# A change to a kernel

A Trainium2 kernel in Tile for eight cores. Each change is traced through the code before it is run; then its result is given, and at the end why.

## The inputs

From the reference program:

~~~python
D_MODEL = 1024
BATCH = 1
SEQ = 1024
DEPTH = 2
N_MIXERS = 2
HEAD_DIM = 64
N_HEADS = D_MODEL // HEAD_DIM
Q_BLOCK = 128
CONV_WIDTH = 31
CONV_INNER = D_MODEL
FFN_DIM = 2816
FFN_CONV_WIDTH = 3
EPS = 1e-6
N_A = (DEPTH + 1) // 2
N_B = DEPTH // 2
kernel_name = "fox_conformer_convffn_hybrid"
_drawn_inputs = setup_float32
def setup_float32(seed: int = 0) -> dict:
    key = jax.random.key(0)
    ks = iter(jax.random.split(key, 32))
    D, H, C, F = D_MODEL, N_HEADS, CONV_INNER, FFN_DIM
    out_scale = (2 * DEPTH) ** -0.5
    def nrm(shape, scale):
        return jax.random.normal(next(ks), shape, jnp.float32) * scale
    def gain(shape):
        return 1.0 + nrm(shape, 0.02)
    x = jax.random.normal(next(ks), (BATCH, SEQ, D), jnp.float32)
    fg_base = jnp.linspace(0.0, 4.0, H, dtype=jnp.float32)
    return {
        "x": x,
        "fox_norm_g": gain((N_A, D)),
        "fox_w_in": nrm((N_A, D, 3 * D + H), D ** -0.5),
        "fox_b_f": fg_base[None, :] + nrm((N_A, H), 0.1),
        "fox_q_g": gain((N_A, H, HEAD_DIM)),
        "fox_k_g": gain((N_A, H, HEAD_DIM)),
        "fox_w_o": nrm((N_A, D, D), D ** -0.5 * out_scale),
        "conv_norm_g": gain((N_B, D)),
        "conv_w_pw1": nrm((N_B, D, 2 * C), D ** -0.5),
        "conv_b_pw1": nrm((N_B, 2 * C), 0.02),
        "conv_w_dw": nrm((N_B, CONV_WIDTH, C), CONV_WIDTH ** -0.5),
        "conv_b_dw": nrm((N_B, C), 0.02),
        "conv_ln_g": gain((N_B, C)),
        "conv_w_pw2": nrm((N_B, C, D), C ** -0.5 * out_scale),
        "conv_b_pw2": nrm((N_B, D), 0.02),
        "ffn_norm_g": gain((DEPTH, D)),
        "ffn_w_up": nrm((DEPTH, D, 2 * F), D ** -0.5),
        "ffn_w_dw": nrm((DEPTH, FFN_CONV_WIDTH, 2 * F), FFN_CONV_WIDTH ** -0.5),
        "ffn_b_dw": nrm((DEPTH, 2 * F), 0.02),
        "ffn_w_down": nrm((DEPTH, F, D), F ** -0.5 * out_scale),
    }
def setup_float32(seed=0):
    import zlib
    import numpy as np
    out = dict(_drawn_inputs(seed))
    spreads = {}
    factors = {'fox_norm_g': 7.938,
     'fox_q_g': 8.0,
     'fox_k_g': 8.0,
     'conv_norm_g': 42.18,
     'conv_b_pw1': 40.837,
     'conv_b_dw': 38.148,
     'conv_ln_g': 62.578,
     'conv_b_pw2': 22.042,
     'ffn_norm_g': 4.776,
     'ffn_b_dw': 5.086}
    for name, (base, spread) in spreads.items():
        noise = np.random.default_rng([zlib.crc32(name.encode()), seed]).standard_normal(out[name].shape)
        drawn = base * np.exp(spread * noise) if base else spread * noise
        out[name] = __import__('jax').numpy.asarray(drawn.astype(out[name].dtype))
    for name, factor in factors.items():
        out[name] = (out[name] * factor).astype(out[name].dtype)
    return out
def setup_inputs():
    return {k: jnp.asarray(v).astype(jnp.bfloat16) for k, v in setup_float32(0).items()}
~~~

## The kernel

This version passes the check below. Parts that the changes do not touch are left out, as marked.

~~~python
from concourse import mybir
import concourse.bass as bass
from concourse.replica_groups import get_cc_xor_peer_info
from concourse.masks import make_identity, make_upper_triangular, make_causal_mask
D = mybir.dt
BF = D.bfloat16
F = D.float32
FR = D.float32r
A = mybir.ActivationFunctionType
O = mybir.AluOpType
X = mybir.AxisListType.X
EPS = 1e-6
ALL = [list(range(8))]
AX = ("core_a", "core_b", "hbm")
CW = (128, 128, 96)
def input_shard_spec():
    return {
        "fox_q_g": (None, AX, None),
        "fox_k_g": (None, AX, None),
        "fox_b_f": (None, AX),
        "conv_w_dw": (None, None, AX),
        "conv_b_dw": (None, AX),
    }
def kernel(tc, ins, outs):
# ... lines 25 to 29 left out
    def act_table(i):
        return act.add_instruction(mybir.InstLoadActFuncSet(
            name=nc.get_next_instruction_name(), act_func_set_id=i, ins=[], outs=[]))
    act_table(6)
    with tc.sbuf_pool(name="per", bufs=1) as per, tc.sbuf_pool(name="wts", bufs=1) as wts:
        idb = per.tile([128, 128], BF, name="idb")
        make_identity(nc, idb[:])
        idf = per.tile([128, 128], F, name="idf")
        make_identity(nc, idf[:])
        idr = per.tile([128, 128], FR, name="idr")
        dve.tensor_copy(idr[:], idf[:])
        onesf = per.tile([128, 128], F, name="onesf")
        dve.memset(onesf[:], 1.0)
        onesr = per.tile([128, 128], FR, name="onesr")
        dve.tensor_copy(onesr[:], onesf[:])
        onesb = per.tile([128, 1], BF, name="onesb")
        dve.memset(onesb[:], 1.0)
        dumb = per.tile([128, 512], BF, name="dumb")
        dve.memset(dumb[:], 0.0)
        def warm(bank, n, rhs=None, cols=512):
            for _ in range(n):
                pe.matmul(bank, lhsT=idb[:] if rhs is not None else dumb[:, 0:128],
                          rhs=dumb[:, 0:cols] if rhs is None else rhs, start=True, stop=True, skip_group_check=True)
        mhalf = per.tile([128, 8], F, name="mhalf")
        dve.memset(mhalf[:], -0.5)
        mask = per.tile([128, 128], BF, name="mask")
        make_causal_mask(nc, mask[:], -1e30)
        trif = per.tile([128, 128], F, name="trif")
        make_upper_triangular(nc, trif[:], 1.0)
        trir = per.tile([128, 128], FR, name="trir")
        dve.tensor_copy(trir[:], trif[:])
        xres = per.tile([128, 8, 128], F, name="xres")
        V1T = per.tile([128, 40], F, name="V1T")
        V2T = per.tile([128, 3], F, name="V2T")
        wq = per.tile([128, 32], F, name="wq")
        epsc = per.tile([128, 1], F, name="epsc")
        dve.memset(epsc[:], EPS)
        F2T = per.tile([128, 4, 3, 4], F, name="F2T")
        hb2 = per.tile([128, 1], F, name="hb2")
        oT = per.tile([128, 8, 128], BF, name="oT")
        with tc.sbuf_pool(name="p1", bufs=1, reuse_waits="tile") as p1, \
                tc.psum_pool(name="ps1", bufs=1, reuse_waits="tile") as ps:
            xb = [p1.tile([128, 1024], BF, name=f"xb{j}") for j in range(8)]
            gr = p1.tile([8, 128], BF, name="gr")
            win = p1.tile([128, 8, 386], BF, name="win")
            row = p1.tile([1, 264], BF, name="row")
            wv = ins["fox_w_in"][0].rearrange("(k p) n -> p k n", p=128)
            xown = p1.tile([128, 1024], BF, name="xown")
# ... lines 78 to 94 left out
            wo = wts.tile([128, 8, 1024], BF, name="wo")
# ... lines 96 to 98 left out
            def load_up(l, gate=None):
                t = wts.tile([128, 2, 8, 352], BF, name=f"up{l}", tag="up")
                if gate is not None:
                    dve.tensor_copy(t[0:1, :, 0:8:4, 0], gate[0:1, 0:2, 0:2])
                wu = ins["ffn_w_up"][l].rearrange("(k p) n -> p k n", p=128)
                for g in range(2):
                    for k in range(0, 8, 4):
                        sp.dma_start(out=t[:, g, k:k + 4, :],
                                     in_=wu[:, k:k + 4, bass.ds(pid * 352 + g * 2816, 352)])
                return t
            def wd_tiles(l):
                return [wts.tile([128, n, 1024], BF, name=f"wd{l}{c}", tag=f"wd{c}") for c, n in enumerate((8, 8, 4, 2))]
            def load_wd(l, ts, parts, gate=None):
                wv_ = ins["ffn_w_down"][l].rearrange("(r c) d -> c r d", r=8)
                for c, r0, r1 in parts:
# ... lines 114 to 126 left out
            V1 = p1.tile([40, 128], BF, name="V1")
# ... lines 128 to 130 left out
            Wr = p1.tile([32, 128], BF, name="Wr")
# ... lines 132 to 138 left out
            V2 = p1.tile([3, 128], BF, name="V2")
# ... lines 140 to 142 left out
            F2 = p1.tile([4, 4, 352], BF, name="F2")
# ... lines 144 to 151 left out
            pw1 = wts.tile([128, 2, 8, 128], BF, name="pw1")
# ... lines 153 to 155 left out
            gT = p1.tile([128, 8], F, name="gT")
            W = p1.tile([128, 8, 386], FR, name="W")
            gg = p1.tile([128, 130], F, name="gg")
            QT = p1.tile([66, 2, 1024], FR, name="QT")
            KT = p1.tile([66, 2, 1024], FR, name="KT")
            vS = p1.tile([128, 8, 128], BF, name="vS")
            fl = p1.tile([128, 8, 2], F, name="fl")
            hl = p1.tile([128, 8, 2, 2], FR, name="hl")
            qs = [p1.tile([128, 2, 66], F, name=f"qs{j}") for j in range(3)]
            for t in qs:
                dve.memset(t[:, :, 64:66], 1.0)
            ks = p1.tile([128, 8, 2, 66], F, name="ks")
            b1 = p1.tile([128, 8], F, name="b1")
            rsx = p1.tile([128, 8], F, name="rsx")
            xT, tps, pps, pqs, sqs_, rrs, tqs = {}, {}, {}, {}, {}, {}, {}
            def pT(j):
                t = [ps.tile([128, 8, 128], BF, name="tp", tag="sm", bufs=4) for _ in range(2)]
                for k in range(8):
                    pe.transpose(t[k // 4][:, k % 4, :], xb[j][:, k * 128:(k + 1) * 128], idb[:])
                tps[j] = t
                xT[j] = p1.tile([128, 8, 128], FR, name="xT", bufs=3)
            def dT(j):
                dve.tensor_copy(xT[j][:, 0:4, :], tps[j][0][:, 0:4, :])
            def aT(j):
                act.copy(xT[j][:, 4:8, :], tps[j][1][:, 0:4, :])
            def pPP(j):
                pp = ps.tile([128, 1024], F, name="pp", tag="big", bufs=2)
                for k in range(8):
                    pe.matmul(pp[:, 0:386], lhsT=xT[j][:, k, :], rhs=W[:, k, :], start=(k == 0), stop=(k == 7))
                pps[j] = pp
            def aPQ(j):
                pqs[j] = p1.tile([128, 386], F, name="pq", bufs=3)
                act.copy(pqs[j][:], pps[j][:, 0:386])
            def gSQ(j):
                sqs_[j] = p1.tile([128, 4, 64], F, name="sq", bufs=2)
                pq = pqs[j]
                pool.tensor_tensor(sqs_[j][:].rearrange("p a b -> p (a b)"), pq[:, 0:256], pq[:, 0:256], O.mult)
            def dSS(j):
                rrs[j] = p1.tile([128, 4], F, name="rr", bufs=3)
                dve.reduce_sum(rrs[j][:], sqs_[j][:], axis=X)
            def aRR(j):
                act.activation(rrs[j][:], rrs[j][:], A.Ln, scale=1.0 / 64, bias=b1[:, j:j + 1])
                act.activation(rrs[j][:], rrs[j][:], A.Exp, scale=-0.5)
            def dQS(j):
                pq, rr, q_ = pqs[j], rrs[j], qs[j % 3]
                for h in range(2):
                    dve.scalar_tensor_tensor(q_[:, h, 0:64], pq[:, h * 64:h * 64 + 64], rr[:, h:h + 1],
                                             gg[:, h * 64:h * 64 + 64], O.mult, O.mult)
                dve.scalar_tensor_tensor(fl[:, j, :], pq[:, 384:386], rsx[:, j:j + 1], gg[:, 128:130], O.mult, O.add)
            def gKS(j):
                for h in range(2):
                    pool.tensor_scalar(ks[:, j, h, 0:64], pqs[j][:, 128 + h * 64:192 + h * 64],
                                       rrs[j][:, 2 + h:3 + h], None, O.mult)
            def aVS(j):
                act.activation(vS[:, j, :], pqs[j][:, 256:384], A.Copy, scale=rsx[:, j:j + 1])
            def pTQ(j):
                t = ps.tile([128, 512], F, name="tq", tag="sm", bufs=4)
                if j >= 6:
                    warm(t[:, 256:512], 7, cols=256)
                for h in range(2):
                    pe.transpose(t[0:66, h * 128:h * 128 + 128], qs[j % 3][:, h, :], idf[:])
                tqs[j] = t
            def aQT(j):
                act.copy(QT[:, :, j * 128:(j + 1) * 128], tqs[j][0:66, 0:256].rearrange("p (h t) -> p h t", h=2))
            ch = {}
            def cD1(g):
                f_ = fl[:, g * 4:g * 4 + 4, :]
                nm = p1.tile([128, 4, 2], F, name="nm", bufs=2)
                na = p1.tile([128, 4, 2], F, name="na", bufs=2)
                dve.tensor_scalar(nm[:], f_, 0.0, None, O.min)
                dve.scalar_tensor_tensor(na[:], nm[:], 2.0, f_, O.mult, O.subtract)
                ch[g] = (nm, na)
            def cA2(g):
                nm, na = ch[g]
                act.activation(na[:], na[:], A.Exp)
                act.activation(na[:], na[:], A.Ln, bias=1.0)
            def cD3(g):
                nm, na = ch[g]
                L = p1.tile([128, 4, 2], F, name="L", bufs=2)
                dve.tensor_tensor(L[:], na[:], nm[:], O.subtract)
                g4 = slice(4 * g, 4 * g + 4)
                dve.tensor_copy(hl[:, g4, 0, :], L[:])
                dve.tensor_tensor(hl[:, g4, 1, :], L[:], hl[:, g4, 0, :].bitcast(F), O.subtract)
            def cPm(g, pc, prev, first):
                for jp in prev:
                    a0 = max(0, jp + 1 - 4 * g)
                    pe.matmul(pc[:, 4 * a0:16].rearrange("p (a b) -> p a b", b=4), lhsT=onesr[:],
                              rhs=hl[:, jp].rearrange("p b c -> p (b c)").unsqueeze(1).to_broadcast([128, 4 - a0, 4]),
                              start=(first and jp == prev[0]), stop=(jp == 4 * g + 2), skip_group_check=True)
            def cP0(g):
                pcs[g] = ps.tile([128, 512], F, name="pc", tag="sm", bufs=4)
                if g:
                    cPm(g, pcs[g], list(range(4 * g)), True)
            pcs = {}
            def cP4(g):
                g4 = slice(4 * g, 4 * g + 4)
                if g not in pcs:
                    cP0(g)
                pc = pcs[g]
                pe.matmul(pc[:, 0:16], lhsT=trir[:], rhs=hl[:, g4].rearrange("p a b c -> p (a b c)"),
                          start=(g == 0), stop=False, skip_group_check=True)
                cPm(g, pc, list(range(4 * g, 4 * g + 3)), False)
                ch[g] = pc
            def cD5(g):
                pc = ch[g]
                g4 = slice(4 * g, 4 * g + 4)
                cu = p1.tile([128, 4, 2], F, name="cu", bufs=2)
                dve.reduce_sum(cu[:], pc[:, 0:16].rearrange("p (j s h) -> p j h s", s=2, h=2), axis=X)
                cb = p1.tile([128, 4, 2], BF, name="cb", bufs=2)
                dve.tensor_copy(cb[:], cu[:])
                dve.tensor_copy(ks[:, g4, :, 64], cb[:])
                dve.tensor_tensor(ks[:, g4, :, 65], cu[:], cb[:], O.subtract)
            tks = {}
            def pTK(j):
                t = ps.tile([128, 512], F, name="tk", tag="sm", bufs=4)
                if j == 3:
                    warm(t[:, 256:512], 5, cols=256)
                for h in range(2):
                    pe.transpose(t[0:66, h * 128:h * 128 + 128], ks[:, j, h, :], idf[:])
                tks[j] = t
            def aKT(j):
                act.copy(KT[:, :, j * 128:(j + 1) * 128], tks[j][0:66, 0:256].rearrange("p (h t) -> p h t", h=2))
# ... lines 278 to 280 left out
            def pS(i, h):
                n = (i + 1) * 128
                S = ps.tile([128, 1024], F, name="S", tag="big", bufs=2)
                for c0 in range(0, n, 512):
                    c1 = min(n, c0 + 512)
                    pe.matmul(S[:, c0:c1], lhsT=QT[:, h, i * 128:(i + 1) * 128], rhs=KT[:, h, c0:c1],
                              start=True, stop=c1 < n, skip_group_check=True)
                pe.matmul(S[:, n - 128:n], lhsT=idb[:], rhs=mask[:], start=False, stop=True, skip_group_check=True)
                Ss[i, h] = S
            def dM(i, h):
                n = (i + 1) * 128
                m = p1.tile([128, 3], F, name="m", bufs=6)
                dve.reduce_max(m[:, 0:1], Ss[i, h][:, 0:n], axis=X, negate=True)
                st[i, h] = [m, None, None, None]
            def aE(i, h):
                n = (i + 1) * 128
                P = p1.tile([128, 1024], BF, name="P", bufs=4)
                m = st[i, h][0]
                le[0] = act.activation(P[:, 0:n], Ss.pop((i, h))[:, 0:n], A.Exp, bias=m[:, 0:1], scale=1.0,
                                       accum_out=m[:, 1:2])
                st[i, h][1] = P
            def pPT(i, h):
                t = ps.tile([128, 8, 128], BF, name="pt", tag="sm", bufs=4)
                for k in range(i + 1):
                    pe.transpose(t[:, k, :], st[i, h][1][:, k * 128:(k + 1) * 128], idb[:])
                st[i, h][2] = t
            def cPT(i, h):
                t = st[i, h][2]
                PT = p1.tile([128, 8, 128], BF, name="PT", bufs=3)
                (act.copy if (h == 0 and i >= 5) else dve.tensor_copy)(PT[:, 0:i + 1, :], t[:, 0:i + 1, :])
                m = st[i, h][0]
                dve.reciprocal(m[:, 2:3], m[:, 1:2])
                st[i, h][3] = PT
            pvs = {}
            def pV(i, h):
                PT = st[i, h][3]
                t = ps.tile([128, 512], F, name="pv", tag="sm", bufs=4)
                if 0 < i < 4:
                    warm(t[:, 64:512], (0, 3, 1, 1)[i], cols=448)
                for k in range(i + 1):
                    pe.matmul(t[:, 0:64], lhsT=PT[:, k, :], rhs=vS[:, k, h * 64:h * 64 + 64],
                              start=(k == 0), stop=(k == i))
                pvs[i, h] = t
            ob = {}
            def aOb(i, h):
                if h == 0:
                    ob[i] = p1.tile([128, 128], BF, name="ob", bufs=3)
                act.activation(ob[i][:, h * 64:h * 64 + 64], pvs.pop((i, h))[:, 0:64], A.Copy,
                               scale=st[i, h][0][:, 2:3])
            def aO(i):
                t2 = ps.tile([128, 8, 128], BF, name="ot", tag="sm", bufs=4)
                pe.transpose(t2[:, 0, :], ob[i][:], idb[:])
                dve.tensor_copy(oT[:, i, :], t2[:, 0, :])
            units = [(i, h) for i in (1, 2, 3, 4, 5, 6, 7, 0) for h in range(2)]
            U = len(units)
# ... lines 336 to 350 left out
            def vecs():
                t = ps.tile([128, 8, 128], BF, name="tv", tag="sm", bufs=4)
# ... lines 353 to 366 left out
                t = ps.tile([128, 8, 128], BF, name="tx", tag="sm", bufs=4)
# ... lines 368 to 370 left out
            def ggs():
                rowf = p1.tile([1, 132], F, name="rowf")
                dve.scalar_tensor_tensor(rowf[:, 0:128], row[:, 0:128], 0.125, row[:, 128:256], O.mult, O.mult)
                dve.tensor_copy(rowf[:, 128:130], row[:, 256:258])
                pg = ps.tile([128, 512], F, name="pg", tag="sm", bufs=4)
                pe.matmul(pg[:, 0:130], lhsT=onesf[0:1, :], rhs=rowf[:, 0:130], start=True, stop=True)
                dve.tensor_copy(gg[:], pg[:, 0:130])
            E = mybir.EngineType
            jk = p1.tile([128, 1024], BF, name="jk")
            sso = p1.tile([128, 1], F, name="sso")
            ssA = p1.tile([128, 8, 1], F, name="ssA")
            ssv = ssA[:].rearrange("p a b -> p (a b)")
            def wsc(k):
                if k >= 4 and k % 2:
                    act.activation(W[:, k, :], win[:, k, :], A.Copy, scale=gT[:, k:k + 1])
                else:
                    dve.tensor_scalar(W[:, k, :], win[:, k, :], gT[:, k:k + 1], None, O.mult)
            with tc.manual_schedule(engines={E.PE, E.Activation, E.DVE}):
                dm = ps.tile([128, 1024], F, name="dm", tag="big", bufs=2)
                warm(dm[:, 0:512], 9)
                tp = ps.tile([128, 8, 128], BF, name="tp", tag="sm", bufs=4)
# ... lines 392 to 496 left out
        tc.add_manual_dep(tl.ins, le[0].ins.name,
                          mybir.DependencyInfo(mybir.DependencyClass.NoSync, mybir.DependencyReason.DATA), reason="table")
        with tc.sbuf_pool(name="p2", bufs=1, reuse_waits="tile") as p2, \
                tc.psum_pool(name="ps2", bufs=1, reuse_waits="tile") as ps:
            def peer(arm, r, x):
                return get_cc_xor_peer_info(arm.logical - arm.logical % 8 + r, x, node_id_4=arm.node_id_4)
            def bank(nm):
                return ps.tile([128, 512], F, name=nm, tag="b", bufs=8)
            pw2 = wts.tile([128, 8, 1024], BF, name="pw2", tag="wo")
            pw2v = ins["conv_w_pw2"][0].rearrange("(r p) d -> p r d", p=128)
            def a2a(src, dst):
                with tc.collective(replica_groups=ALL, shared_outs=[dst], sems=1) as cc:
                    inc = cc.remote_dma_broadcast_einops(dst, src, remote_sem=cc.sems[0],
                                                         rearrange="R p S f -> S p R f")
                    cc.wait_inc(cc.sems[0], inc, acquire=[dst])
            def rstd_diag(ss):
                v = p2.tile([128, 2], F, name="rv", bufs=2)
                dve.tensor_scalar(v[:, 0:1], ss, 1.0 / 1024, EPS, O.mult, O.add)
                pool.tensor_tensor(v[:, 1:2], v[:, 0:1], mhalf[:, 0:1], O.pow)
                dg = p2.tile([128, 128], FR, name="rdg", bufs=2)
                dve.tensor_scalar(dg[:], idf[:], v[:, 1:2], None, O.mult)
                return dg
            def rstd_mm(dg):
                pr = bank("pr")
                pe.matmul(pr[:, 0:128], lhsT=onesr[:], rhs=dg[:], start=True, stop=True)
                return pr
            class ResidAG:
                def __init__(self, produce, res, gcol):
                    self.hx = [p2.tile([128, 8, 2, 128], BF, name=f"hx{c}", bufs=1) for c in range(4)]
                    self.R = p2.tile([128, 8, 128], F, name="Rg", bufs=1)
                    self.x = xn = p2.tile([128, 8, 128], F, name="xn", bufs=2)
# ... lines 528 to 532 left out
                    def pmm(c):
                        for m in range(2):
                            pe.matmul(pss[:, 0:1], lhsT=sqs[c][:, m, :], rhs=onesb[:], start=(c == 0 and m == 0),
                                      stop=(c == 3 and m == 1))
                    for c in range(4):
# ... lines 538 to 541 left out
                        xg = p2.tile([128, 2, 128], BF, name="xg", bufs=4)
# ... lines 543 to 549 left out
                        sq = p2.tile([128, 2, 128], BF, name="sqx", bufs=4)
# ... lines 551 to 554 left out
                    pmm(2)
                    warm(bank("wm")[:, 0:256], 6, cols=256)
                    pmm(3)
                    self.dg = rstd_diag(pss[:, 0:1])
                    self.wait(0)
                    self.wait(1)
                def wait(self, c):
                    self.cc.wait_inc(self.cc.sems[c], self.inc, acquire=[self.hx[c][:] if c < 4 else self.R[:]])
                def finish(self, after=None):
                    pr = rstd_mm(self.dg)
                    rs = p2.tile([128, 128], F, name="rsn", bufs=2)
                    dve.tensor_copy(rs[:], pr[:, 0:128])
                    self.cc.remote_dma_broadcast_einops(self.R[:], rs[:], remote_sem=self.cc.sems[4],
                                                        repeat="R p f -> S p R f")
                    for c in (2, 3, 4):
                        self.wait(c)
                    self.ctx.__exit__(None, None, None)
                    return after(self.R) if after else None
            def proj_T(w, a):
                def produce(c):
                    b = bank("po")
                    for m in range(2):
                        mm = 2 * c + m
                        for r in range(8):
                            pe.matmul(b[:, m * 128:(m + 1) * 128], lhsT=w[:, r, mm * 128:(mm + 1) * 128],
                                      rhs=a[:, r, :], start=(r == 0 and m == 0), stop=(r == 7),
                                      skip_group_check=True)
                    return b
                return produce
            def proj_H(w, a):
                bs = [bank("po") for _ in range(4)]
                def mm(m, r, start):
                    pe.matmul(bs[m // 2][:, (m % 2) * 128:(m % 2 + 1) * 128], lhsT=w[:, r, m * 128:(m + 1) * 128],
                              rhs=a[:, r, :], start=start, stop=(r == 7), skip_group_check=True)
# ... lines 589 to 591 left out
                def produce(c):
                    for m in (2 * c, 2 * c + 1):
                        for r in range(4, 8):
                            mm(m, r, False)
                    return bs[c]
                return produce
            def ffn_up(l, up, ag, after):
                hx, Rg = ag.hx, ag.R
                def mms(c, bk, order):
                    for kc, t, g, m in order:
                        k = 2 * kc + m
                        pe.matmul(bk[t][g][:], lhsT=up[:, g, k, c * 128:c * 128 + 128],
                                  rhs=hx[kc][:, 4 * t:4 * t + 4, m, :], start=(k == 0), stop=(k == 7))
                def mmt(b, c0, w_, gs):
                    for k in range(8):
                        for n, (g, t) in enumerate([(g, t) for g in gs for t in range(2)]):
                            pe.matmul(b[n * w_:n * w_ + w_, :], lhsT=up[:, g, k, c0:c0 + w_],
                                      rhs=hx[k // 2][:, 4 * t:4 * t + 4, k % 2, :], start=(k == 0), stop=(k == 7),
                                      skip_group_check=True, tile_position=(0, n * w_))
# ... lines 611 to 617 left out
                aA = [p2.tile([128, n, 128], BF, name=f"aA{c}", bufs=1) for c, n in enumerate((8, 8, 4, 2))]
                us, acs, prev = {}, {}, []
                RA = p2.tile([128, 4, 128], F, name="RA", bufs=1)
                RB = p2.tile([128, 4, 128], F, name="RB", bufs=1)
                v4_ = "p (r t) -> p r t"
                def taps(u, o, fw, cv, k, p=128):
                    dve.scalar_tensor_tensor(cv[:], u[:, o - 2 + k:o + 510 + k], fw[:, k:k + 1], cv[:], O.mult, O.add)
                def ident(u, o, fw, cv):
                    act.activation(cv[:], u[:, o:o + 512], A.Identity, bias=fw[:, 3:4], scale=fw[:, 2:3])
                def gate(out_, sg, v, eng):
                    eng.tensor_tensor(out_, sg, v, O.mult)
                def unit(c, t, bk):
# ... lines 630 to 632 left out
                    cv = [p2.tile([128, 512], F, name=f"cv{g}", bufs=2) for g in range(2)]
                    sg = p2.tile([128, 512], F, name="sg", bufs=2)
                    R_ = Rg[:, 4 * t:4 * t + 4, :] if c < 2 else RA[:]
                    def scale(g):
                        if t == 0:
                            dve.memset(u[g][:, 0:2], 0.0)
                        dve.tensor_tensor(u[g][:, o:o + 512].rearrange(v4_, r=4), bk[g][:].rearrange(v4_, r=4), R_, O.mult)
                        if c == 2:
                            dve.tensor_copy(u[g][64:128, 0:2], u[g][0:64, 512:514])
                        ident(u[g], o, fw[g], cv[g])
                    scale(0)
                    if prev:
                        prev[0]()
                    scale(1)
                    if c < 2:
                        s1 = p2.tile([128, 512], F, name="s1", bufs=2)
                        act.activation(s1[:], u[1][:, o - 1:o + 511], A.Copy, scale=fw[1][:, 1:2])
                    taps(u[0], o, fw[0], cv[0], 1)
                    if prev:
                        prev[1]()
                    if c < 2:
                        pool.tensor_tensor(cv[1][:], cv[1][:], s1[:], O.add)
                    def p0():
                        taps(u[0], o, fw[0], cv[0], 0)
                        act.activation(sg[:], cv[0][:], A.Silu)
                    def p1():
                        if c == 2:
                            taps(u[1], o, fw[1], cv[1], 1)
                        taps(u[1], o, fw[1], cv[1], 0)
                        gate(acs[c][:, 4 * t:4 * t + 4, :].rearrange("p r t -> p (r t)"), sg[:], cv[1][:], pool)
                    prev[:] = [p0, p1]
                def unit_b(b):
                    u = p2.tile([128, 1026], F, name="u0", bufs=2)
                    cv = p2.tile([128, 512], F, name="cv0", bufs=2)
                    sg = p2.tile([128, 512], F, name="sg", bufs=2)
                    dve.memset(u[:, 0:2], 0.0)
                    prev[0]()
                    dve.tensor_tensor(u[:, 2:514].rearrange(v4_, r=4), b[:].rearrange(v4_, r=4), RB[:], O.mult)
                    for q in (0, 64):
                        dve.tensor_copy(u[q + 32:q + 64, 0:2], u[q:q + 32, 512:514])
                    ident(u, 2, FB[:, l, :], cv)
                    prev[1]()
                    taps(u, 2, FB[:, l, :], cv, 1)
                    taps(u, 2, FB[:, l, :], cv, 0)
                    act.activation(sg[64:128], cv[0:64], A.Silu)
                    gate(acs[3][64:128].rearrange("p r t -> p (r t)"), sg[64:128], cv[64:128], dve)
                with tc.collective(replica_groups=ALL, shared_outs=[a[:] for a in aA], sems=3) as cc:
                    def send(c):
                        return cc.remote_dma_broadcast_einops(aA[c][:], acs[c][:], remote_sem=cc.sems[c],
                                                              rearrange="R p S f -> S p R f")
                    for c in range(3):
                        bk = bk0
                        if c == 1:
                            bk = [[bank("pu") for _ in range(2)] for _ in range(2)]
                            mms(c, bk, o1)
                        elif c == 2:
                            bk = [[bank("pu") for _ in range(2)]]
                            for g in range(2):
                                mmt(bk[0][g], 256, 64, [g])
                            bb = bank("pu")
                            mmt(bb, 320, 32, [0, 1])
                        us[c] = [p2.tile([128, 1026], F, name=f"u{g}", bufs=2) for g in range(2)]
                        acs[c] = p2.tile([128, 8, 128], BF, name="ac", bufs=2)
                        for t in range(2 if c < 2 else 1):
                            unit(c, t, bk[t])
                            if c == 1 and t == 0:
                                send(0)
                                for h in range(2):
                                    act.copy(RA[64 * h:64 * h + 64], Rg[64 * h:64 * h + 64, 4 * h:4 * h + 4, :])
                            if c == 0:
                                for h in (2 * t, 2 * t + 1):
                                    act.copy(RB[32 * h:32 * h + 32], Rg[32 * h:32 * h + 32, 4 * (h % 2):4 * (h % 2) + 4, :])
                    send(1)
                    acs[3] = p2.tile([128, 4, 128], BF, name="acB", bufs=1)
                    unit_b(bb)
# ... lines 708 to 737 left out
                def produce(c4):
                    for mi in range(2):
                        m = 2 * c4 + mi
                        for c, r in [(2, r) for r in range(4)] + [(3, r) for r in range(2)]:
                            pe.matmul(bs[c4][:, mi * 128:(mi + 1) * 128],
                                      lhsT=wd[c][:, r, m * 128:(m + 1) * 128], rhs=aA[c][:, r, :],
                                      start=False, stop=(c == 3 and r == 1), skip_group_check=True)
                    return bs[c4]
                return produce
            with tc.manual_schedule(engines={E.PE, E.Pool, E.DVE, E.Activation}):
                wm = bank("wm")
                warm(wm[:], 6, rhs=oT[:, 4:8, :].rearrange("p a b -> p (a b)"))
                oA = p2.tile([128, 8, 128], BF, name="oA")
                a2a(oT[:], oA[:])
                ist = p2.tile([128, 32], F, name="ist")
                dve.tensor_tensor(ist[:], idf[:, 0:32], idf[:, 32:64], O.add)
                dve.tensor_tensor(ist[:], ist[:], idf[:, 64:96], O.add)
                dve.tensor_tensor(ist[:], ist[:], idf[:, 96:128], O.add)
                wst = p2.tile([128, 32, 32], BF, name="wst")
                dve.tensor_tensor(wst[:], ist[:].unsqueeze(1).to_broadcast([128, 32, 32]),
                                  wq[:].unsqueeze(2).to_broadcast([128, 32, 32]), O.mult)
                FA = p2.tile([128, 4, 4], F, name="FA")
                FB = p2.tile([128, 2, 4], F, name="FB")
# ... lines 761 to 764 left out
                cU = p2.tile([128, 4, 1056], BF, name="cU")
                dve.memset(cU[:, :, 0:32], 0.0)
                ag = ResidAG(proj_T(wo, oA), xres, 0)
                def load_pw2(R):
                    dve.tensor_copy(pw2[0:1, 0:8:2, 0], R[0:1, 0:4, 0])
                    for r in range(0, 8, 2):
                        sp.dma_start(out=pw2[:, r:r + 2, :], in_=pw2v[:, r:r + 2, :])
# ... lines 772 to 774 left out
                xb2 = p2.tile([128, 8, 128], F, name="xb2")
            cO = p2.tile([128, 8, 128], BF, name="cO")
            v4 = "p (r t) -> p r t"
            with tc.manual_schedule(engines={E.PE, E.Pool, E.DVE, E.Activation}):
                bk = [[bank("pw") for _ in range(2)] for _ in range(2)]
                def pwm(t, g, kc):
                    for m in range(2):
                        k = 2 * kc + m
                        pe.matmul(bk[t][g][:], lhsT=pw1[:, g, k, :], rhs=hx[kc][:, 4 * t:4 * t + 4, m, :],
                                  start=(k == 0), stop=(k == 7))
                a_ = [p2.tile([128, 512], F, name="cv0", bufs=2) for _ in range(2)]
                g_ = [p2.tile([128, 512], F, name="cv1", bufs=2) for _ in range(2)]
                cu = [p2.tile([128, 512], BF, name="cu", bufs=2) for _ in range(2)]
                def scale_r(dst, b, t):
                    dve.tensor_tensor(dst[:].rearrange(v4, r=4), b[:].rearrange(v4, r=4), Rg[:, 4 * t:4 * t + 4, :], O.mult)
                def sig(t):
                    act.activation(g_[t][:], g_[t][:], A.Tanh, bias=hb2[:], scale=0.5)
                    act.activation(g_[t][:], g_[t][:], A.Copy, bias=0.5, scale=0.5)
                def shifts(t):
                    n = 0
                    for q in range(4):
                        for s in range(4):
                            o = 31 - s + t * 512
                            e = (dve.tensor_copy, act.copy, dve.tensor_copy, dve.tensor_copy,
                                 pool.tensor_copy)[n % 5]
                            n += 1
                            e(cU[32 * s:32 * s + 32, q, o:o + 512], cu[t][32 * q:32 * q + 32, :])
                def glu(t):
                    dve.scalar_tensor_tensor(cu[t][:], a_[t][:], V2T[:, 1:2], g_[t][:], O.add, O.mult)
                def conv(t):
                    b = bank("pc")
                    for a in range(8):
                        for q in range(4):
                            pe.matmul(b[32 * q:32 * q + 32, :], lhsT=wst[:, q * 8 + a, :],
                                      rhs=cU[:, q, t * 512 + 4 * a:t * 512 + 4 * a + 512],
                                      start=(a == 0), stop=(a == 7), skip_group_check=True, tile_position=(0, 32 * q))
                    act.activation(cO[:, 4 * t:4 * t + 4, :].rearrange("p r t -> p (r t)"), b[:], A.Identity,
                                   bias=V2T[:, 0:1])
                for kc in range(4):
                    pwm(0, 1, kc)
                    pwm(0, 0, kc)
                    if kc == 0:
                        wd1 = wd_tiles(1)
                        def load_next(R):
                            t = load_up(1, R)
                            load_wd(1, wd1, [(0, 0, 8)], R)
                            return t
                        up1 = ag.finish(load_next)
                        for m in range(8):
                            pool.tensor_scalar(xb2[:, m, :], x2[:, m, :], V1T[:, 32 + m:33 + m], None, O.add)
                for g in (1, 0):
                    for kc in range(4):
                        pwm(1, g, kc)
                scale_r(g_[0], bk[0][1], 0)
                scale_r(a_[0], bk[0][0], 0)
                sig(0)
                glu(0)
                scale_r(g_[1], bk[1][1], 1)
                shifts(0)
                sig(1)
                warm(bank("wm")[:, 0:256], 4, cols=256)
                conv(0)
                scale_r(a_[1], bk[1][0], 1)
                glu(1)
                shifts(1)
                warm(bank("wm")[:, 0:256], 6, cols=256)
                conv(1)
                cA = p2.tile([128, 8, 128], BF, name="oA")
                warm(bank("wm")[:], 5)
                a2a(cO[:], cA[:])
                load_wd(1, wd1, [(1, 0, 4)], cA)
                pG = bank("pG")
                for r in range(8):
                    pe.matmul(pG[:, 0:128], lhsT=cA[:, r, :], rhs=cA[:, r, :], start=(r == 0), stop=(r == 7))
                gd = p2.tile([128, 128], F, name="gd")
                gs = p2.tile([128, 1], F, name="gs")
                dve.scalar_tensor_tensor(gd[:], pG[:, 0:128], 1.0, idf[:], O.mult, O.mult, accum_out=gs[:])
                warm(bank("wm")[:], 5)
                pr = rstd_mm(rstd_diag(gs[:]))
                warm(bank("wm")[:], 3)
                z = p2.tile([128, 8, 128], BF, name="z")
                for r2 in range(4):
                    zf = p2.tile([128, 2, 128], F, name="zf", bufs=3)
# ... lines 858 to 861 left out
            with tc.manual_schedule(engines={E.PE, E.Pool, E.DVE, E.Activation}):
                ag = ResidAG(proj_H(pw2, z), xb2, 16)
                x3 = ag.x
                x3r = p2.tile([128, 8, 128], FR, name="x3r")
                act.copy(x3r[:], x3[:])
                finb = wts.tile([128, 4, 8, 256], BF, name="fin", tag="wo")
                fin = [finb[:, c, :, :] for c in range(4)]
                def load_last(R):
                    for f in fin[0:2]:
                        dve.memset(f, 0.0)
                    for f in fin[2:4]:
                        act.copy(f.rearrange("p (a r) t -> p a (r t)", a=4),
                                 dumb[:].unsqueeze(1).to_broadcast([128, 4, 512]))
                    load_wd(1, wd1, [(1, 4, 8), (2, 0, 8), (3, 0, 8)], R)
                aA, _ = ffn_up(1, up1, ag, load_last)
                bs = [bank("pf") for _ in range(4)]
                def fmm(s, c):
                    for c_, r in [(c, r) for r in range(8)] if c < 2 else [(2, r) for r in range(4)] + [(3, r) for r in range(2)]:
                        pe.matmul(bs[s][:, 0:256], lhsT=aA[c_][:, r, :], rhs=wd1[c_][:, r, s * 256:(s + 1) * 256],
                                  start=False, stop=(c_ == 3 and r == 1), skip_group_check=True)
                fos = [p2.tile([128, 256], BF, name="fo", bufs=4) for _ in range(4)]
                with tc.collective(replica_groups=ALL, shared_outs=[finb[:]], sems=4) as cc:
# ... lines 884 to 886 left out
                    for s, c in ((0, 0), (0, 1), (1, 0), (1, 1), (2, 0), (2, 1), (3, 0), (0, 2), (1, 2), (2, 2),
                                 (3, 1), (3, 2)):
                        fmm(s, c)
                        if c == 2:
                            (act.copy if s % 2 else dve.tensor_copy)(fos[s][:], bs[s][:, 0:256])
                    for arm in tc.SwitchCoreId([E.Pool]):
                        me = arm.logical % 8
# ... lines 894 to 909 left out
~~~

## The check

Each version is built for the chip and then run in the instruction-level simulator with its race detector on. The run must end, and the outputs must be finite and agree with the reference within bounds. A version can fail by a data race, a semaphore race, a deadlock, NaN or inf, wrong values, a read of memory that it has not written, or a refusal by the build. The simulator fills memory that was never written with NaN and refuses most reads of bytes that still belong to an earlier tile. Tile gives a tile its slot at its first write; tiles of one tag take their slots in the order in which the code first writes them, while other ready work may be reordered; a deadlock over slots is found when the kernel is built.

## Change 1, to the kernel above

~~~diff
--- before.py
+++ after.py
@@ -43,7 +43,7 @@
         onesr = per.tile([128, 128], FR, name="onesr")
         dve.tensor_copy(onesr[:], onesf[:])
         onesb = per.tile([128, 1], BF, name="onesb")
-        dve.memset(onesb[:], 1.0)
+        dve.memset(onesb[:], 1.0 / 1024)
         dumb = per.tile([128, 512], BF, name="dumb")
         dve.memset(dumb[:], 0.0)
         def warm(bank, n, rhs=None, cols=512):
@@ -509,10 +509,9 @@
                     inc = cc.remote_dma_broadcast_einops(dst, src, remote_sem=cc.sems[0],
                                                          rearrange="R p S f -> S p R f")
                     cc.wait_inc(cc.sems[0], inc, acquire=[dst])
-            def rstd_diag(ss):
+            def rstd_diag(ms):
                 v = p2.tile([128, 2], F, name="rv", bufs=2)
-                dve.tensor_scalar(v[:, 0:1], ss, 1.0 / 1024, EPS, O.mult, O.add)
-                pool.tensor_tensor(v[:, 1:2], v[:, 0:1], mhalf[:, 0:1], O.pow)
+                pool.tensor_scalar(v[:, 1:2], ms, EPS, -0.5, O.add, O.pow)
                 dg = p2.tile([128, 128], FR, name="rdg", bufs=2)
                 dve.tensor_scalar(dg[:], idf[:], v[:, 1:2], None, O.mult)
                 return dg
@@ -555,7 +554,9 @@
                     pmm(2)
                     warm(bank("wm")[:, 0:256], 6, cols=256)
                     pmm(3)
-                    self.dg = rstd_diag(pss[:, 0:1])
+                    ms = p2.tile([128, 1], F, name="ms", bufs=2)
+                    dve.tensor_copy(ms[:], pss[:, 0:1])
+                    self.dg = rstd_diag(ms[:])
                     self.wait(0)
                     self.wait(1)
                 def wait(self, c):
@@ -640,28 +641,37 @@
                         if c == 2:
                             dve.tensor_copy(u[g][64:128, 0:2], u[g][0:64, 512:514])
                         ident(u[g], o, fw[g], cv[g])
-                    scale(0)
-                    if prev:
-                        prev[0]()
-                    scale(1)
                     if c < 2:
+                        scale(0)
+                        if prev:
+                            prev[0]()
+                        scale(1)
                         s1 = p2.tile([128, 512], F, name="s1", bufs=2)
                         act.activation(s1[:], u[1][:, o - 1:o + 511], A.Copy, scale=fw[1][:, 1:2])
-                    taps(u[0], o, fw[0], cv[0], 1)
-                    if prev:
-                        prev[1]()
-                    if c < 2:
+                        taps(u[0], o, fw[0], cv[0], 1)
+                        if prev and (c, t) != (1, 1):
+                            prev[1]()
                         pool.tensor_tensor(cv[1][:], cv[1][:], s1[:], O.add)
+                        if prev and (c, t) == (1, 1):
+                            prev[1]()
+                    else:
+                        acs[3] = p2.tile([128, 4, 128], BF, name="acB", bufs=1)
+                        unit_b(bb, lambda: scale(0))
+                        scale(1)
+                        taps(u[0], o, fw[0], cv[0], 1)
                     def p0():
                         taps(u[0], o, fw[0], cv[0], 0)
                         act.activation(sg[:], cv[0][:], A.Silu)
                     def p1():
-                        if c == 2:
-                            taps(u[1], o, fw[1], cv[1], 1)
                         taps(u[1], o, fw[1], cv[1], 0)
                         gate(acs[c][:, 4 * t:4 * t + 4, :].rearrange("p r t -> p (r t)"), sg[:], cv[1][:], pool)
                     prev[:] = [p0, p1]
-                def unit_b(b):
+                    if c == 2:
+                        taps(u[1], o, fw[1], cv[1], 1)
+                        p0()
+                        taps(u[1], o, fw[1], cv[1], 0)
+                        gate(acs[c][:, 0:4, :].rearrange("p r t -> p (r t)"), sg[:], cv[1][:], dve)
+                def unit_b(b, scale_a):
                     u = p2.tile([128, 1026], F, name="u0", bufs=2)
                     cv = p2.tile([128, 512], F, name="cv0", bufs=2)
                     sg = p2.tile([128, 512], F, name="sg", bufs=2)
@@ -672,10 +682,12 @@
                         dve.tensor_copy(u[q + 32:q + 64, 0:2], u[q:q + 32, 512:514])
                     ident(u, 2, FB[:, l, :], cv)
                     prev[1]()
+                    send(1)
                     taps(u, 2, FB[:, l, :], cv, 1)
+                    scale_a()
                     taps(u, 2, FB[:, l, :], cv, 0)
                     act.activation(sg[64:128], cv[0:64], A.Silu)
-                    gate(acs[3][64:128].rearrange("p r t -> p (r t)"), sg[64:128], cv[64:128], dve)
+                    gate(acs[3][64:128].rearrange("p r t -> p (r t)"), sg[64:128], cv[64:128], pool)
                 with tc.collective(replica_groups=ALL, shared_outs=[a[:] for a in aA], sems=3) as cc:
                     def send(c):
                         return cc.remote_dma_broadcast_einops(aA[c][:], acs[c][:], remote_sem=cc.sems[c],
@@ -687,10 +699,10 @@
                             mms(c, bk, o1)
                         elif c == 2:
                             bk = [[bank("pu") for _ in range(2)]]
+                            bb = bank("pu")
+                            mmt(bb, 320, 32, [0, 1])
                             for g in range(2):
                                 mmt(bk[0][g], 256, 64, [g])
-                            bb = bank("pu")
-                            mmt(bb, 320, 32, [0, 1])
                         us[c] = [p2.tile([128, 1026], F, name=f"u{g}", bufs=2) for g in range(2)]
                         acs[c] = p2.tile([128, 8, 128], BF, name="ac", bufs=2)
                         for t in range(2 if c < 2 else 1):
@@ -702,9 +714,6 @@
                             if c == 0:
                                 for h in (2 * t, 2 * t + 1):
                                     act.copy(RB[32 * h:32 * h + 32], Rg[32 * h:32 * h + 32, 4 * (h % 2):4 * (h % 2) + 4, :])
-                    send(1)
-                    acs[3] = p2.tile([128, 4, 128], BF, name="acB", bufs=1)
-                    unit_b(bb)
                     cc.wait_inc(cc.sems[0], 16, acquire=[aA[0][:]])
                     cc.wait_inc(cc.sems[1], 16, acquire=[aA[1][:]])
                     for arm in tc.SwitchCoreId([E.Pool]):
@@ -753,6 +762,7 @@
                 dve.tensor_tensor(ist[:], idf[:, 0:32], idf[:, 32:64], O.add)
                 dve.tensor_tensor(ist[:], ist[:], idf[:, 64:96], O.add)
                 dve.tensor_tensor(ist[:], ist[:], idf[:, 96:128], O.add)
+                dve.tensor_scalar(ist[:], ist[:], 0.5, None, O.mult)
                 wst = p2.tile([128, 32, 32], BF, name="wst")
                 dve.tensor_tensor(wst[:], ist[:].unsqueeze(1).to_broadcast([128, 32, 32]),
                                   wq[:].unsqueeze(2).to_broadcast([128, 32, 32]), O.mult)
@@ -789,18 +799,16 @@
                     dve.tensor_tensor(dst[:].rearrange(v4, r=4), b[:].rearrange(v4, r=4), Rg[:, 4 * t:4 * t + 4, :], O.mult)
                 def sig(t):
                     act.activation(g_[t][:], g_[t][:], A.Tanh, bias=hb2[:], scale=0.5)
-                    act.activation(g_[t][:], g_[t][:], A.Copy, bias=0.5, scale=0.5)
-                def shifts(t):
-                    n = 0
-                    for q in range(4):
-                        for s in range(4):
-                            o = 31 - s + t * 512
-                            e = (dve.tensor_copy, act.copy, dve.tensor_copy, dve.tensor_copy,
-                                 pool.tensor_copy)[n % 5]
-                            n += 1
-                            e(cU[32 * s:32 * s + 32, q, o:o + 512], cu[t][32 * q:32 * q + 32, :])
+                    act.activation(a_[t][:], a_[t][:], A.Identity, bias=V2T[:, 1:2])
+                def shifts(t, part=range(16)):
+                    for n in part:
+                        q, sh = n // 4, n % 4
+                        o = 31 - sh + t * 512
+                        e = (dve.tensor_copy, act.copy, dve.tensor_copy, dve.tensor_copy,
+                             pool.tensor_copy)[n % 5]
+                        e(cU[32 * sh:32 * sh + 32, q, o:o + 512], cu[t][32 * q:32 * q + 32, :])
                 def glu(t):
-                    dve.scalar_tensor_tensor(cu[t][:], a_[t][:], V2T[:, 1:2], g_[t][:], O.add, O.mult)
+                    dve.scalar_tensor_tensor(cu[t][:], g_[t][:], 1.0, a_[t][:], O.add, O.mult)
                 def conv(t):
                     b = bank("pc")
                     for a in range(8):
@@ -808,6 +816,8 @@
                             pe.matmul(b[32 * q:32 * q + 32, :], lhsT=wst[:, q * 8 + a, :],
                                       rhs=cU[:, q, t * 512 + 4 * a:t * 512 + 4 * a + 512],
                                       start=(a == 0), stop=(a == 7), skip_group_check=True, tile_position=(0, 32 * q))
+                    return b
+                def conv_out(t, b):
                     act.activation(cO[:, 4 * t:4 * t + 4, :].rearrange("p r t -> p (r t)"), b[:], A.Identity,
                                    bias=V2T[:, 0:1])
                 for kc in range(4):
@@ -830,15 +840,17 @@
                 sig(0)
                 glu(0)
                 scale_r(g_[1], bk[1][1], 1)
-                shifts(0)
+                shifts(0, range(5))
+                scale_r(a_[1], bk[1][0], 1)
+                shifts(0, range(5, 16))
                 sig(1)
                 warm(bank("wm")[:, 0:256], 4, cols=256)
-                conv(0)
-                scale_r(a_[1], bk[1][0], 1)
+                b0 = conv(0)
                 glu(1)
                 shifts(1)
+                conv_out(0, b0)
                 warm(bank("wm")[:, 0:256], 6, cols=256)
-                conv(1)
+                conv_out(1, conv(1))
                 cA = p2.tile([128, 8, 128], BF, name="oA")
                 warm(bank("wm")[:], 5)
                 a2a(cO[:], cA[:])
@@ -848,7 +860,7 @@
                     pe.matmul(pG[:, 0:128], lhsT=cA[:, r, :], rhs=cA[:, r, :], start=(r == 0), stop=(r == 7))
                 gd = p2.tile([128, 128], F, name="gd")
                 gs = p2.tile([128, 1], F, name="gs")
-                dve.scalar_tensor_tensor(gd[:], pG[:, 0:128], 1.0, idf[:], O.mult, O.mult, accum_out=gs[:])
+                dve.scalar_tensor_tensor(gd[:], pG[:, 0:128], 1.0 / 1024, idf[:], O.mult, O.mult, accum_out=gs[:])
                 warm(bank("wm")[:], 5)
                 pr = rstd_mm(rstd_diag(gs[:]))
                 warm(bank("wm")[:], 3)
@@ -884,7 +896,7 @@
                     for m in range(8):
                         pe.matmul(bs[m // 2][:, (m % 2) * 128:(m % 2 + 1) * 128], lhsT=x3r[:, m, :], rhs=idr[:],
                                   start=(m % 2 == 0), stop=False, skip_group_check=True)
-                    for s, c in ((0, 0), (0, 1), (1, 0), (1, 1), (2, 0), (2, 1), (3, 0), (0, 2), (1, 2), (2, 2),
+                    for s, c in ((0, 0), (1, 0), (2, 0), (3, 0), (0, 1), (1, 1), (0, 2), (1, 2), (2, 1), (2, 2),
                                  (3, 1), (3, 2)):
                         fmm(s, c)
                         if c == 2:
~~~

### Trace

1. Hunks in order.
 - `onesb` (bf16 [128,1]) becomes 1/1024.
 - `rstd_diag` takes a mean. One Pool `tensor_scalar` replaces a DVE scale-add and a Pool pow, and `v[:, 0:1]` is no longer touched.
 - `ResidAG` gets a new tile `ms` (fp32 [128,1], bufs=2), copied from `pss`.
 - `unit` moves `prev[1]()` at (1,1), calls `unit_b` from inside c == 2, and finishes c == 2 inline.
 - `unit_b` gets `scale_a` and `send(1)`, and its gate goes to Pool.
 - For c == 2, `bb` is filled before `bk`. The trailing `send(1)`, `acB` and `unit_b` lines go.
 - `ist` is halved.
 - `sig`, `shifts`, `glu` and `conv` are recast, and the call order around them changes.
 - `gd` carries 1/1024.
 - `fmm` pairs are permuted.

2. Is the mean right everywhere? `pmm` sums `sqs[c][:, m, :]` times `onesb` over 4 chunks × 2 × 128 partitions = 1024 channels, so `pss[:, 0:1]` is now sum/1024; 2^-10 is exact in bf16. The other printed caller passes `gs`, accumulated from `pG * (1.0 / 1024) * idf`, which is also a mean. Both then get EPS and power -0.5 once. Phase 1 takes its sums along the free axis into `ssA`, and its consumers are partly left out; no printed line there reads `onesb`.

3. Is the Pool operand legal? The Trainium skill says GPSIMD cannot touch PSUM. `pss` is PSUM, but `dve.tensor_copy(ms[:], pss[:, 0:1])` puts it in SBUF first, and `gs` is a p2 tile. Immediates EPS and -0.5 follow the argument order of the removed `dve.tensor_scalar`. The next DVE line reads only `v[:, 1:2]`, which Pool writes, so unwritten column 0 is never read.

4. Names and scope of the FFN move. `unit` reads `bb`, `unit_b` and `acs`; `unit_b` reads `send`. All are locals of `ffn_up`, bound before `unit(2, 0, ...)` runs: `bb = bank("pu")` is in the c == 2 branch above it, and `send` is defined at the collective's opening.

5. The `prev` chain. At (0,0) it is empty. At (0,1) `prev[0]` and `prev[1]` are those of (0,0). At (1,0) they are those of (0,1). At (1,1), `prev[0]` of (1,0) runs between the scales, and `prev[1]` runs after the Pool add. At c == 2, `unit_b` calls both closures of (1,1). Unit 2's own remainder is inline: tap 1 on `u[1]`, `p0()`, tap 0, gate. Each tap occurs once: `ident` gives k=2, then 1, then 0, for both g. The closures left in `prev` have no printed caller afterwards; lines 708–737 are left out.

6. Does `send(1)` ship complete data? `acs[1][:, 0:4]` is gated by `p1` of (1,0) during (1,1), and `acs[1][:, 4:8]` by `prev[1]()` on the line just above `send(1)`. Tile tracks those writes. Semaphore use stays one send on `sems[0]` and one on `sems[1]`, with both `wait_inc(..., 16)` still after them. Sends of chunks 2 and 3 lie in left-out lines; `acs[2]` and `acs[3]` are both written, under the same names, before that region.

7. Can slot rotation deadlock, since `unit_b`'s tiles are now first written before unit 2's?
 - Tag `u0`, by first write: us[0], us[1], unit_b, us[2]; bufs=2. unit_b takes us[0]'s slot; its last reader is the (0,1) `p0`, run in (1,0). us[2] takes us[1]'s slot; its last reader is `prev[0]()` in `unit_b`, ahead of `scale_a()`.
 - `cv0`: unit_b takes the slot of (1,0), read last by the Silu during (1,1). Unit 2 takes that of (1,1), read last by the Silu in `prev[0]()`, before the `ident` of `scale_a`.
 - `sg`: unit_b takes that of (1,0), freed by the gate in (1,1). Unit 2 takes that of (1,1), freed by the gate in `prev[1]()`.
 - `u1` and `cv1`: unit 2's come in `scale(1)`, after all of `unit_b`. The slots used are those of us[0] and (1,0), already drained.
 - `ac`: acs[2] takes the slot of acs[0], freed by `send(0)`.
 No wait points to a later instruction of its own queue.

8. At (1,1), could the Pool add ahead of the (1,0) gate block? The add needs `cv[1]` from `ident` and `s1`, both from ACT in the same unit, issued before it. The (1,1) `cv1` was first written in `scale(1)`, over the slot of (0,1), whose gate ran in (1,0). So it does not wait for the postponed gate.

9. PSUM in c == 2. `bb` and two `bk` banks are three of eight; the c == 1 banks hold four. The three new ones need c == 0 banks, drained by DVE `scale` in (0,0) and (0,1). `mmt(bb, 320, 32, [0, 1])` fills rows 0–127 in four 32-row groups, and each `bk` fills 2 × 64. `scale_a` reads `bk[0][0]` after PE's write, by dependency. Both `RA` halves are written at (1,0) and all four `RB` quarters during c == 0, before these reads.

10. The Pool gate in `unit_b` uses partitions 64–127 of `sg`, `cv` and `acs[3]`, all SBUF. `sg[64:128]` comes from the Silu and `cv` from `ident` and both taps. Unit 2's DVE gate covers the same range as before, since t = 0 gives `0:4`.

11. GLU algebra. The old product was (a+b)·(0.5·tanh+0.5). The new one is (tanh+1)·(a+b), twice that, and `ist` × 0.5 halves `wst` before it is built. The doubling is exact in bf16 barring overflow, and bias `V2T[:, 0:1]` is added after the convolution, so it needs no scaling. Left-out lines 761–764 could read `ist`; the printed reader is only `wst`.

12. Does `sig(t)` read `a_[t]` written? `scale_r(a_[0], ...)` precedes `sig(0)`; `scale_r(a_[1], bk[1][0], 1)` now stands between the two parts of `shifts(0)`, ahead of `sig(1)`. Its bank was filled by the earlier `pwm(1, g, kc)` loop. Parts `range(5)` and `range(5, 16)` cover n = 0–15 with the old engine choice: n=0 is q0, sh0; n=5 is q1, sh1; n=15 is q3, sh3.

13. Conv order. Convolution 0 reads `cU` columns 0 to 28+511 = 539. `shifts(1)` writes from 31-3+512 = 540, so the early writes cannot spoil it. Bank `b0` lives until `conv_out(0, b0)`; PE allocates nothing between `conv(0)` and the following `warm`, so at most a few banks are held. ACT performs its `shifts(1)` copies first; they depend on `glu(1)`, not on `conv_out(0)`, so there is no cycle. Both halves of `cO` are written before `a2a(cO[:], cA[:])`.

14. `fmm` permutation: s=0 gets c 0,1,2 at positions 1, 5, 7; s=1 at 2, 6, 8; s=2 at 3, 9, 10; s=3 at 4, 11, 12. All twelve pairs occur once, and each bank ends with c=2, whose last matmul has `stop`. Banks open through `start=(m % 2 == 0)` on `x3r`, before the loop. Each copy follows its own stop and touches its own bank, while PE goes on in another.

15. Space grows only by two tiny `ms` slots. Weighing all: the riskiest new access is unit 2's `u0` slot taken over after the reversed first-write order; it is closed by `prev[0]()` standing before `scale_a()`. Remaining doubt lies in the left-out sends and in Pool pow with immediates. The forecast is a pass.

Verdict before the run: it passes the check (chance of passing: 86 in 100).

### Result

The version was refused by the build.

~~~text
AssertionError: tensor_scalar on nc.gpsimd: op0=add and op1=pow must each be one of bypass, add, subtract, mult, max, min, is_equal, is_gt, is_ge, is_le, is_lt, the Pool engine's TENSOR_SCALAR op set (neuron-cc: NCC_IXCG966 "Instruction engine check failed (Pool)"; a bit-vector op pair is a Vector-engine-only form there, NCC_IBIR766). not_equal and the bit-vector ops run on nc.vector.tensor_scalar; divide, pow, mod and abs_max on neither engine's tensor_scalar
~~~

## Trying a fix

The message refuses a `tensor_scalar` on `nc.gpsimd` with op0=add and op1=pow: add is in the Pool set, pow is not, and pow is allowed on neither engine's `tensor_scalar`. The change set this off in `rstd_diag` with `pool.tensor_scalar(v[:, 1:2], ms, EPS, -0.5, O.add, O.pow)`, the only printed line with that pair. The version before took the power by `pool.tensor_tensor` against `mhalf`, which passed. A repair has to supply (mean + EPS) to the power -0.5 from allowed forms, without scaling again, because both callers already pass means. Moving the pair to DVE would be refused too. Splitting it on Pool keeps the DVE scale-add away and serves both callers in one place. No other printed `tensor_scalar` uses pow.

~~~diff
--- before.py
+++ after.py
@@ -512,5 +512,6 @@
             def rstd_diag(ms):
                 v = p2.tile([128, 2], F, name="rv", bufs=2)
-                pool.tensor_scalar(v[:, 1:2], ms, EPS, -0.5, O.add, O.pow)
+                pool.tensor_scalar(v[:, 0:1], ms, EPS, None, O.add)
+                pool.tensor_tensor(v[:, 1:2], v[:, 0:1], mhalf[:, 0:1], O.pow)
                 dg = p2.tile([128, 128], FR, name="rdg", bufs=2)
                 dve.tensor_scalar(dg[:], idf[:], v[:, 1:2], None, O.mult)
~~~

A single-op Pool add already builds for `xb2`, and the Pool `tensor_tensor` with pow is the form that passed before. Column 0 of `v` is written before the power reads it, on the same partitions, and Tile orders the pair. `mhalf` is still filled with -0.5. No tile is added. The remaining risk is a second fault that the refusal hid, in the reordered FFN units or the left-out readers of `onesb`; the printed orders and slots hold. Chance of passing: 87 in 100.

The patched version passed the check.

The run confirms that the Pool add followed by the Pool power against `mhalf` builds, and that the rest of the change passes with it; the patched version was not run on a chip. The patch cures the fault and keeps the mean input. It gives up only the single-instruction form: two Pool instructions stand where one was meant. For the `ResidAG` caller, EPS could instead be added where `ms` is copied, if `rstd_diag` no longer added it and the `gs` caller added its own; that form was not run.

## Why change 1 failed

The rule comes from the message: each op of a Pool `tensor_scalar` must belong to that instruction's own set, whatever Pool accepts in another instruction. Before the change, the power was a Pool `tensor_tensor` whose exponent came from a tile filled by `dve.memset(mhalf[:], -0.5)`, and the DVE `tensor_scalar` before it carried only mult and add.

On a chip. The build refuses this version, so no program exists and nothing reaches a chip.

The trace in hindsight. Step 3 went wrong. It settled memory and argument order, saying the immediates "follow the argument order of the removed `dve.tensor_scalar`", and never asked whether Pool's `tensor_scalar` takes `O.pow`. The removed DVE line and the removed Pool line each carried a part of the new combination, in other forms, so neither showed it to be legal.

The printed code gave the hint: `rstd_diag` took its -0.5 from a tile, `mhalf`, where an immediate would look simpler, and every other printed Pool `tensor_scalar` uses mult or add. That hint is not proof; the op set itself is stated by the message. Step 15 named "Pool pow with immediates" as a remaining doubt and still forecast a pass.

The regrouped FFN and convolution code of steps 4 to 14 stays in the patched version, which passed, so the check found no fault there. Step 13's lowest first-written column, 31-3+512 = 540, and step 14's twelve pairs recount correctly. The mean of step 2 stays as well, with 1/1024 in `onesb` and `gd`.

To carry over. When a change puts an op into a `tensor_scalar`, as here a power that was a `tensor_tensor` with a constant tile, check each op against the set of that instruction on that engine. By the message, `pow` is in neither the Pool nor the Vector engine's set. The engine taking the op in another instruction, and operands being in SBUF, do not settle it.
